# A change to a kernel

A Trainium2 kernel in raw Bass. Each change is traced through the code before it is run; then its result is given, and at the end why.

## The inputs

From the reference program:

~~~python
D_MODEL = 1024
BATCH = 1
SEQ = 256
DEPTH = 2
DEC_BATCH = 8
DEC_SEQ = 4
PAST_LEN = 2048
PAGE_SIZE = 128
N_A_LAYERS = DEPTH // 2
N_B_LAYERS = DEPTH - N_A_LAYERS
N_DENSE = (DEPTH + 1) // 2
N_MOE = DEPTH // 2
CONV_CH = D_MODEL
CONV_W = 31
HEAD_DIM = 64
N_HEADS = D_MODEL // HEAD_DIM
N_KV_HEADS = 4
GROUP = N_HEADS // N_KV_HEADS
WINDOW = 128
BLOCK = WINDOW
NUM_BUCKETS = 32
MAX_DISTANCE = 128
D_FF = 2816
N_EXPERTS = 8
TOP_K = 2
D_FF_EXPERT = 3584
EPS = 1e-6
kernel_name = 'yoco_conformer_swa_sink_moe_step'
_drawn_inputs = setup_inputs
def setup_inputs(seed: int = 0) -> dict:
    key = jax.random.key(seed)
    ks = iter(jax.random.split(key, 40))
    def nrm(shape, scale):
        return jax.random.normal(next(ks), shape, jnp.float32) * scale
    def gain(shape):
        return 1.0 + nrm(shape, 0.02)
    HD = N_HEADS * HEAD_DIM
    return {
        'x_prompt': nrm((BATCH, SEQ, D_MODEL), 1.0),
        'x_sample': nrm((DEC_BATCH, DEC_SEQ, D_MODEL), 1.0),
        'state_conv': nrm((N_A_LAYERS, DEC_BATCH, CONV_W - 1, CONV_CH), 0.5),
        'cache_k_win': nrm((DEC_BATCH, WINDOW, N_KV_HEADS, HEAD_DIM), 1.0),
        'cache_v_win': nrm((DEC_BATCH, WINDOW, N_KV_HEADS, HEAD_DIM), 1.0),
        'g_conv_norm': gain((N_A_LAYERS, D_MODEL)),
        'w_pw1': nrm((N_A_LAYERS, D_MODEL, 2 * CONV_CH), D_MODEL ** -0.5),
        'b_pw1': nrm((N_A_LAYERS, 2 * CONV_CH), 0.02),
        'w_dw': nrm((N_A_LAYERS, CONV_W, CONV_CH), CONV_W ** -0.5),
        'b_dw': nrm((N_A_LAYERS, CONV_CH), 0.02),
        'g_ln': gain((N_A_LAYERS, CONV_CH)),
        'b_ln': nrm((N_A_LAYERS, CONV_CH), 0.02),
        'w_pw2': nrm((N_A_LAYERS, CONV_CH, D_MODEL), CONV_CH ** -0.5),
        'b_pw2': nrm((N_A_LAYERS, D_MODEL), 0.02),
        'g_kv_norm': gain((D_MODEL,)),
        'w_kv': nrm((D_MODEL, 2 * N_KV_HEADS * HEAD_DIM), D_MODEL ** -0.5),
        'g_k_norm': gain((HEAD_DIM,)),
        'g_attn_norm': gain((N_B_LAYERS, D_MODEL)),
        'w_q': nrm((N_B_LAYERS, D_MODEL, HD), D_MODEL ** -0.5),
        'g_q_norm': gain((N_B_LAYERS, HEAD_DIM)),
        'sinks': nrm((N_B_LAYERS, N_HEADS), 1.0),
        'w_o': nrm((N_B_LAYERS, HD, D_MODEL), HD ** -0.5),
        'rel_bias': nrm((NUM_BUCKETS, N_HEADS), 0.5),
        'g_ffn_norm': gain((N_DENSE, D_MODEL)),
        'w_gate': nrm((N_DENSE, D_MODEL, D_FF), D_MODEL ** -0.5),
        'w_up': nrm((N_DENSE, D_MODEL, D_FF), D_MODEL ** -0.5),
        'w_down': nrm((N_DENSE, D_FF, D_MODEL), D_FF ** -0.5),
        'g_moe_norm': gain((N_MOE, D_MODEL)),
        'w_router': nrm((N_MOE, D_MODEL, N_EXPERTS), D_MODEL ** -0.5),
        'w_e_gate': nrm((N_MOE, N_EXPERTS, D_MODEL, D_FF_EXPERT), D_MODEL ** -0.5),
        'w_e_up': nrm((N_MOE, N_EXPERTS, D_MODEL, D_FF_EXPERT), D_MODEL ** -0.5),
        'w_e_down': nrm((N_MOE, N_EXPERTS, D_FF_EXPERT, D_MODEL), D_FF_EXPERT ** -0.5),
    }
def setup_inputs(seed=0):
    import zlib
    import numpy as np
    out = dict(_drawn_inputs(seed))
    spreads = {}
    factors = {'g_kv_norm': 8.09,
     'g_attn_norm': 27.073,
     'g_q_norm': 35.761,
     'sinks': 18.446,
     'g_ffn_norm': 3.633,
     'b_ln': 2.754,
     'g_moe_norm': 8.0}
    for name, (base, spread) in spreads.items():
        noise = np.random.default_rng([zlib.crc32(name.encode()), seed]).standard_normal(out[name].shape)
        drawn = base * np.exp(spread * noise) if base else spread * noise
        out[name] = __import__('jax').numpy.asarray(drawn.astype(out[name].dtype))
    for name, factor in factors.items():
        out[name] = (out[name] * factor).astype(out[name].dtype)
    return out
~~~

## The kernel

This version passes the check below. Parts that the changes do not touch are left out, as marked.

~~~python
from contextlib import ExitStack
import numpy as np
import concourse.bass as bass
from concourse import mybir
F32 = mybir.dt.float32
F32R = mybir.dt.float32r
I32 = mybir.dt.int32
ALU = mybir.AluOpType
ACT = mybir.ActivationFunctionType
AX = mybir.AxisListType
P = 128
D = 1024
KT_D = D // P
SEQ, NB, DS = 256, 8, 4
NS = NB * DS
T = SEQ + NS
TT = [(0, 128), (128, 128), (256, NS)]
CW = 31
HD, NH, NKV, GR = 64, 16, 4, 4
WIN = 128
FF, FE, NE, TOP_K = 2816, 3584, 8, 2
FT = FF // P
FH = FT // 2
EPS = 1e-6
MASKED = -1e30
UNIT = 2048
BPU = UNIT // P
CH = 256
NCH = FE // CH
UPE = 3 * NCH
LAND, RING = 6, 4
RAW = 4
SLOTS = 128
PASSES = -(-T // SLOTS)
GATES_AT = KT_D + 2
NOT_HERE = 4096.0
PE_CONV = 3
POOL_CONV = 1
DVE_CONV = KT_D - PE_CONV
TAPS_BETWEEN = 6
TAPS = 8
GROUPS = [range(a, min(a + TAPS, CW)) for a in range(0, CW, TAPS)]
DOWN_UNITS = -(-KT_D * FH // BPU)
U_PW1 = 0
U_PW2 = U_PW1 + KT_D
U_GU = [U_PW2 + KT_D // 2, 0]
U_DOWN = [U_GU[0] + FH, 0]
U_GU[1] = U_DOWN[0] + DOWN_UNITS
U_DOWN[1] = U_GU[1] + FH
U_K = U_DOWN[1] + DOWN_UNITS
U_V = U_K + 1
U_Q = U_V + 1
U_O = U_Q + KT_D // 2
DENSE = U_O + KT_D // 2
DOWN_LAST = KT_D * FH - BPU * (DOWN_UNITS - 1)
VEC = {}
# ... lines 57 to 62 left out
NVEC = _at
CON = {}
# ... lines 65 to 69 left out
NCON = _at
NREL = 33
RLEN = 384
def build(nc, io):
    with ExitStack() as ctx:
        def sb(name, shape, dt=F32, stack=ctx):
            return stack.enter_context(nc.sbuf_tensor(name, shape, dt))
        def sem(name):
            return ctx.enter_context(nc.semaphore(name))
        bank = [ctx.enter_context(nc.psum_tensor(f"bank{i}", [P, 512], F32)) for i in range(8)]
        STAT, MEAN = bank[7], bank[6]
# ... lines 81 to 83 left out
        X = sb("X", [P, KT_D, T])
# ... lines 85 to 93 left out
        def phase(*tensors):
            phases[0] += 1
            with ExitStack() as stack:
                return [sb(f"{n}_{phases[0]}", s, dt, stack) for n, s, dt in tensors]
# ... lines 98 to 113 left out
        bias, S, pT, SS, bias_o = phase(
            *attn, ("bias", [P, 2, GR, 2 * P], F32), ("S", [P, 2, GR * 2 * P], F32),
            ("pT", [P, 2, 512], F32), ("SS", [P, 4, WIN + NS], F32), ("bias_o", [P, 4, NB, DS], F32))[8:]
        raw_flat = raw[:].rearrange("p a t -> p (a t)")
        QZ = raw_flat[:, 0:16 * 64].rearrange("p (n b r) -> p n b r", n=2, b=NB)
        bias_c = raw_flat[:, 1024:1024 + WIN]
        bias_n = small[:, 0, 28:28 + DS]
        r_tok = small[:, 1, 28:31]
        pTc = sq[:].rearrange("p a t -> p (a t)")[:, 0:512]
        pTn = stats[:].rearrange("p a t -> p (a t)")[0:NS, 0:512]
        moe = [("d_hi0", [P, UNIT], F32R), ("d_hi1", [P, UNIT], F32R),
               ("d_lo0", [P, UNIT], F32R), ("d_lo1", [P, UNIT], F32R),
               ("oe_hi", [SLOTS, D], F32R), ("oe_lo", [SLOTS, D], F32R), ("pick", [P, 3, SLOTS], F32),
               ("PT", [SLOTS, T], F32R), ("tok", [P, 3, 2], F32), ("slot_row", [SLOTS, 1], I32),
               ("slot_gate", [SLOTS, 1], F32), ("slot_of", [P, 3, PASSES * NE + 1], F32),
               ("gate_of", [P, 3, PASSES * NE + 1], F32), ("lg", [P, 6, 3, NE], F32), ("rt", [P, 3], F32),
               ("cmp", [P, 2, 3, NE, NE], F32), ("top", [P, 16], F32), ("trips", [1, 2], I32)]
        (d_hi0, d_hi1, d_lo0, d_lo1, oe_hi, oe_lo, pick, PT, tok, slot_row, slot_gate, slot_of, gate_of, lg, rt,
         cmp_, top, trips, xe_hi, xe_lo, xt, silu_g, he, heT_hi, heT_lo) = phase(
            *moe, ("xe_hi", [P, D], F32R), ("xe_lo", [P, D], F32R), ("xt", [SLOTS, D], F32),
            ("silu_g", [P, CH], F32), ("he", [SLOTS, CH], F32), ("heT_hi", [P, CH], F32R), ("heT_lo", [P, CH], F32R))
        Hm, H_tok, zero_row = phase(*moe, ("Hm", [P, KT_D, T], F32), ("H_tok", [P, 3, D], F32),
                                    ("zero_row", [1, D], F32))[-3:]
        d_hi, d_lo = [d_hi0, d_hi1], [d_lo0, d_lo1]
        def v(name, k=0, n=1):
            a = VEC[name][0] + k
            return vec[:, a:a + n]
        def c(name):
            return con[:, CON[name][0]:CON[name][1]]
        ident = c("ident")
# ... lines 144 to 172 left out
        in_bias = [sem("in_bias0"), sem("in_bias1")]
        sc_done, s_ready, nm_ready, es_arg, p_ready, pn_ready = (
            sem(n) for n in ("sc_done", "s_ready", "nm_ready", "es_arg", "p_ready", "pn_ready"))
        pT_done, pT_ready, pv_done, o_hi_ready, o_ready = (
            sem(n) for n in ("pT_done", "pT_ready", "pv_done", "o_hi_ready", "o_ready"))
        kq_copied = sem("kq_copied")
        qz_zero, kq_scaled, rt_done, rt_ready = (sem(n) for n in ("qz_zero", "kq_scaled", "rt_done", "rt_ready"))
        qz_ready, kc_ready, in_bias_s = sem("qz_ready"), sem("kc_ready"), sem("in_bias_s")
        wo_done, x_attn = sem("wo_done"), sem("x_attn")
        hm_ready, lg_done, lg_ready, htok_done, htok_ready, ex_ready, sel_ready, pos_done, route_ready = (
            sem(n) for n in ("hm_ready", "lg_done", "lg_ready", "htok_done", "htok_ready", "ex_ready",
                             "sel_ready", "pos_done", "route_ready"))
        h_stored, rt_inverse, htok_scaled, rows_placed, rows_ready, gates_ready, xt_ready, oe_hi_ready, zero_made, pick_zero, zero_stored, rows_seen = (
            sem(n) for n in ("h_stored", "rt_inverse", "htok_scaled", "rows_placed", "rows_ready", "gates_ready",
                             "xt_ready", "oe_hi_ready", "zero_made", "pick_zero",
                             "zero_stored", "rows_seen"))
        P_ready, gathered, xe_hi_ready, xe_ready, PT_done, PT_ready = (
            sem(n) for n in ("P_ready", "gathered", "xe_hi_ready", "xe_ready", "PT_done", "PT_ready"))
        esilu_ready, he_ready, heT_done, heT_hi_ready, heT_ready = (
            sem(n) for n in ("esilu_ready", "he_ready", "heT_done", "heT_hi_ready", "heT_ready"))
        oe_ready, y_done, y_added = (
            sem(n) for n in ("oe_ready", "y_done", "y_added"))
        stored, conv_stored, kv_stored = sem("stored"), sem("conv_stored"), sem("kv_stored")
        STEPS = [(0, 0), (0, 1), (1, 0), (1, 1), None, (2, 0), (2, 1), (3, 0), (3, 1)]
        TURNS = [0]
        for _step in STEPS:
            TURNS.append(TURNS[-1] + (2 if _step is None else _step[1] + 1))
        owner = [i for i in range(len(STEPS)) for _ in range(TURNS[i + 1] - TURNS[i])]
        OUT_STEPS = [i for i, _step in enumerate(STEPS) if _step is None or _step[0] % 2 == 1]
        FIRST_UNITS = [(0, 0), (0, 1), (1, 0), (1, 1)]
        def sample_out(rows, ng, i):
            return bank[6][rows, 256 * ng:256 * ng + 256].rearrange("p (b i g t) -> p i g b t", b=NB, i=2, g=GR)[:, i]
        def sample_rows(dst, rows, ng):
            return dst[rows, GR * ng:GR * ng + GR, SEQ:T].rearrange("p g (b t) -> p g b t", b=NB)
        def h_number(a, k):
            return KT_D * a + k if a < 3 else 3 * KT_D + 2 * k + (a - 3)
        def toeplitz(head, n_heads, rows, first, cols):
            per_head = P * RLEN
            return bass.AP(tensor=io["rel_rows"].tensor, offset=head * per_head + first,
                           ap=[[RLEN - 1, rows], [per_head, n_heads], [1, cols]])
        h_rows = nc.dram_tensor("h_rows", [T + 1, D], F32, kind="Internal").ap()
        block = ctx.enter_context(nc.Block())
        @block.sync
        def _(sp):
# ... lines 217 to 246 left out
            for half in range(2):
                sp.wait_ge(y_added, n_trips * KT_D + 4 * (half + 1))
                sp.dma_start(io["y"][:, 4 * half:4 * half + 4, :], X[:, 4 * half:4 * half + 4, :]).then_inc(stored, 16)
            sp.wait_ge(stored, 32)
# ... lines 251 to 253 left out
        def _(pe):
            def mm3(out, w, x, start, stop):
                pe.matmul(out, w[0], x[0], start=start, stop=False)
                pe.matmul(out, w[0], x[1], start=False, stop=False)
                return pe.matmul(out, w[1], x[0], start=False, stop=stop)
            def wblock(n, i):
                a, b = i * P, (i + 1) * P
                return w_hi[n % RING][:, a:b], w_lo[n % RING][:, a:b]
            def H(k, a=0, b=T):
                return H_hi[:, k, a:b], H_lo[:, k, a:b]
            def G(k):
                return G_hi[:, k, :], G_lo[:, k, :]
            def wait_h(a, k):
                m = h_number(a, k)
                pe.wait_ge(h_ready[m % 2], m // 2 + 1)
            def mean_part(q, k):
                pe.wait_ge(sq_ready, KT_D * q + k + 1)
                pe.matmul(STAT[:, 0:T], c("mean_d"), sq[:, k % 2, :], start=(k == 0),
                          stop=(k == KT_D - 1)).then_inc(sq_summed, 1)
# ... lines 273 to 378 left out
            def head_mean(i):
                pe.wait_ge(kq_sq, i + 1)
                if i >= 2:
                    pe.wait_ge(kq_sd, i - 1)
                pe.matmul(bank[4 + i % 2][:, 0:T], c("mean_head"), sq[:, i % 2, :], start=True,
                          stop=True).then_inc(kq_ms, 1)
# ... lines 385 to 496 left out
            def route_sums(k):
                pe.wait_ge(sq_ready, KT_D * 4 + k + 1)
                pe.wait_ge(hm_ready, k + 1)
                if k == 0:
                    pe.wait_ge(pick_zero, 1)
                    pe.matmul(STAT[:, 0:32], ident, pick[:, 0, 0:32], start=True, stop=False)
                for i, (t0, nt) in enumerate(TT):
# ... lines 504 to 509 left out
                if k == KT_D - 1:
                    pe.matmul(STAT[:, 0:32], ident, pick[:, 0, 0:32], start=False, stop=True).then_inc(lg_done, 1)
            def to_tokens(k):
                if k >= 4:
                    pe.wait_ge(htok_ready, 3)
                for i, (t0, nt) in enumerate(TT):
                    last = pe.transpose(bank[4 + i][0:nt, P * (k % 4):P * (k % 4) + P], Hm[:, k, t0:t0 + nt], ident)
                if k % 4 == 3:
                    last.then_inc(htok_done, 1)
# ... lines 519 to 543 left out
                    m = TT[j][1]
                    pe.matmul(STAT[0:nt, 32 + NE * i:32 + NE * i + NE], (c("before") if j == i else c("ones"))[0:m, 0:nt],
                              sel[0:m, j, :], start=(j == 0), stop=(j == i))
            for j in range(3):
                m = TT[j][1]
                last = pe.matmul(STAT[:, 64:64 + NE], c("ones")[0:m, :], sel[0:m, j, :], start=(j == 0), stop=(j == 2))
            last.then_inc(pos_done, 1)
            def gather(trip, h):
                pe.wait_ge(xt_ready, 16 * (trip + 1))
                for k in range(4):
                    last = pe.transpose(bank[4 + h][:, P * k:P * k + P], xt[:, (4 * h + k) * P:(4 * h + k + 1) * P], ident)
                last.then_inc(gathered, 1)
            def slot_rows(out):
                for j, (t0, nt) in enumerate(TT):
                    last = pe.matmul(out[:, 0:2], pick[0:nt, j, :], tok[0:nt, j, :], start=(j == 0), stop=(j == 2))
                last.then_inc(rows_placed, 1)
            def turn_picks():
                for j, (t0, nt) in enumerate(TT):
                    last = pe.transpose(bank[7][:, t0:t0 + nt], pick[0:nt, j, :], ident[0:nt, 0:nt])
                last.then_inc(PT_done, 1)
            pe.wait_ge(P_ready, 1)
            slot_rows(bank[0])
            pe.wait_ge(htok_ready, 6)
            gather(0, 0)
            gather(0, 1)
            pe.wait_ge(route_ready, 1)
            n_trips = pe.value_load(trips[0:1, 1:2], min_val=NE, max_val=PASSES * NE)
            def back(trip, k, out=bank[7], banks=1):
                pe.wait_ge(oe_ready, trip * 2 + 2)
                pe.wait_ge(PT_ready, trip + 1)
                if k >= banks:
                    pe.wait_ge(y_added, trip * KT_D + (k - banks + 1))
                if banks == 1 and k == 0:
                    pe.wait_ge(gates_ready, trip + 1)
                pe.matmul(out[:, 0:T], oe_hi[:, P * k:P * k + P], PT[:, :], start=True, stop=False)
                pe.matmul(out[:, 0:T], oe_lo[:, P * k:P * k + P], PT[:, :], start=False, stop=True).then_inc(y_done, 1)
            with pe.Fori(0, n_trips) as trip:
                def gate_up(ch, h):
                    n = DENSE + 2 * ch + h
                    pe.wait_ge(split, trip * (2 * NCH) + n + 1)
                    for k in range(4):
                        kk = 4 * h + k
                        last = mm3(bank[ch % 2][:, :], (xe_hi[:, kk * P:kk * P + P], xe_lo[:, kk * P:kk * P + P]),
                                   (w_hi[n % RING][:, 512 * k:512 * k + 512], w_lo[n % RING][:, 512 * k:512 * k + 512]),
                                   kk == 0, kk == KT_D - 1)
                    last.then_inc(used, 1)
                def turn(ch):
                    pe.wait_ge(he_ready, trip * NCH + ch + 1)
                    for k in range(2):
                        last = pe.transpose(bank[6][:, P * k:P * k + P], he[:, P * k:P * k + P], ident)
                    last.then_inc(heT_done, 1)
                def down(ch):
                    pe.wait_ge(heT_ready, trip * NCH + ch + 1)
                    if ch == 0:
                        pe.wait_ge(oe_ready, trip * 2 + 2)
                    pe.wait_ge(d_split, trip * NCH + ch + 1 + 2)
                    for h in range(2):
                        for k in range(2):
                            a = D * k + 512 * h
                            last = mm3(bank[2 + h][:, :], (heT_hi[:, P * k:P * k + P], heT_lo[:, P * k:P * k + P]),
                                       (d_hi[ch % 2][:, a:a + 512], d_lo[ch % 2][:, a:a + 512]),
                                       ch == 0 and k == 0, ch == NCH - 1 and k == 1)
                    last.then_inc(d_used, 1)
                pe.wait_ge(xe_ready, trip * 2 + 1)
                gate_up(0, 0)
                pe.wait_ge(xe_ready, trip * 2 + 2)
                gate_up(0, 1)
                for ch in range(NCH):
                    if ch + 1 < NCH:
                        gate_up(ch + 1, 0)
                        turn(ch)
                        gate_up(ch + 1, 1)
                    else:
                        with pe.If(trip < n_trips - 1):
                            gather(trip + 1, 0)
                        turn(ch)
                        with pe.If(trip < n_trips - 1):
                            gather(trip + 1, 1)
                    down(ch)
                    if 1 <= ch <= KT_D:
                        back(trip, ch - 1)
                    if ch == GATES_AT:
                        pe.wait_ge(y_added, trip * KT_D + KT_D)
                        turn_picks()
                    if ch == GATES_AT + 1:
                        with pe.If(trip < n_trips - 1):
                            pe.wait_ge(P_ready, trip + 2)
                            pe.wait_ge(PT_ready, trip + 2)
                            slot_rows(bank[7])
            for k in range(KT_D):
                back(n_trips, k, bank[4 + k % 4], 4)
        @block.scalar
        def _(act):
            act.dma_start(con[:], io["con"]).then_inc(in_con, 16)
            act.dma_start(vec[:], io["vec"]).then_inc(in_vec, 16)
            n_hi = 0
            def hi_to(m):
                nonlocal n_hi
                while n_hi < min(m, DENSE):
                    n = n_hi
                    act.wait_ge(landed[n % LAND], 16 * (n // LAND + 1))
                    if n >= RING:
                        act.wait_ge(used, n - RING + 1)
                    cols = DOWN_LAST * P if n in (U_DOWN[0] + DOWN_UNITS - 1, U_DOWN[1] + DOWN_UNITS - 1) else UNIT
                    act.copy(w_hi[n % RING][:, 0:cols], land[n % LAND][:, 0:cols]).then_inc(hi_done, 1)
                    n_hi += 1
            def square(q, src, k):
                if KT_D * q + k >= 2:
                    act.wait_ge(sq_summed, KT_D * q + k - 1)
                act.activation(sq[:, k % 2, :], src[:, k, :], ACT.Square).then_inc(sq_ready, 1)
            def root(q):
                act.wait_ge(sq_summed, KT_D * (q + 1))
                act.activation(sd[:], STAT[:, 0:T], ACT.Sqrt, bias=c("eps")).then_inc(sd_ready, 1)
            def h_hi(a, k, dst):
                m = h_number(a, k)
                act.wait_ge(raw_ready, m + 1)
                act.copy(dst[:, k, :], raw[:, m % RAW, :]).then_inc(h_hi_ready, 1)
            for k in range(KT_D):
                act.wait_ge(in_x[k // 2], 16)
# ... lines 663 to 669 left out
            def tap(w):
                act.wait_ge(u_ready, 1)
                x, scale = Up[:, 0, w:w + SEQ], w_dw[:, 0, w:w + 1]
                if w == 0:
                    act.activation(C[:, 0, 0:SEQ], x, ACT.Identity, scale=scale, bias=v("b_dw", 0)).then_inc(tap_ready, 1)
                else:
                    if w > 4:
                        act.wait_ge(tap_added, w - 4)
                    act.activation(prod[:, w % 4, :], x, ACT.Identity, scale=scale).then_inc(tap_ready, 1)
# ... lines 679 to 718 left out
            for half in range(2):
                for i in range(FH):
# ... lines 721 to 725 left out
                    if half == 1:
                        act.wait_ge(down_done, KT_D)
                    act.copy(A_hi[:, f % (FH + 1), :], raw[:, f % RAW, :]).then_inc(a_hi_ready, 1)
                for d in range(KT_D):
                    hi_to(U_DOWN[half] + min(DOWN_UNITS, FH * d // BPU) + RING)
# ... lines 731 to 741 left out
            def head_copy(i):
                act.wait_ge(kq_done, i + 1)
                act.copy(K[:, i, :] if i < 2 else Q[:, i - 2, :], bank[i if i < 2 else (i - 2) % 4][:, 0:T]).then_inc(kq_copied, 1)
            def head_square(i):
                src = K[:, i, :] if i < 2 else Q[:, i - 2, :]
                act.wait_ge(kq_scaled, i + 1)
                if i >= 2:
                    act.wait_ge(kq_ms, i - 1)
                act.activation(sq[:, i % 2, :], src, ACT.Square).then_inc(kq_sq, 1)
            def head_root(i):
                act.wait_ge(kq_ms, i + 1)
                if i >= 2:
                    act.wait_ge(kq_ready, i - 1)
                act.activation(raw[:, 2 + i % 2, :], bank[4 + i % 2][:, 0:T], ACT.Sqrt, bias=c("eps")).then_inc(kq_sd, 1)
# ... lines 756 to 764 left out
            act.copy(r_tok[:, 0:2], bank[6][:, 0:2])
            act.copy(r_tok[0:NS, 2:3], bank[6][0:NS, 2:3]).then_inc(rt_ready, 1)
            act.wait_ge(rt_ready, 1)
            for i, (t0, nt) in enumerate(TT):
# ... lines 769 to 813 left out
            for s in range(len(STEPS)):
# ... lines 815 to 820 left out
                for m in range(TURNS[s], TURNS[s + 1]):
# ... lines 822 to 824 left out
                    if STEPS[s] is not None:
                        act.copy(pT[:, m % 2, :], bank[4 + m % 2][:, :]).then_inc(pT_ready, 1)
                    elif m == TURNS[s]:
                        act.copy(pTc, bank[4 + m % 2][:, :]).then_inc(pT_ready, 1)
                    else:
                        act.copy(pTn, bank[4 + m % 2][0:NS, :]).then_inc(pT_ready, 1)
                if s == 0:
                    act.wait_ge(kq_ready, 2 + KT_D)
# ... lines 833 to 839 left out
            def expert_hi(trip, ch, j):
                u = 3 * ch + j
                act.wait_ge(landed[(DENSE + u) % LAND], trip * (16 * UPE // LAND) + 16 * ((DENSE + u) // LAND + 1))
                if j < 2:
                    n = DENSE + 2 * ch + j
                    act.wait_ge(used, trip * (2 * NCH) + n - RING + 1)
                    act.copy(w_hi[n % RING][:], land[(DENSE + u) % LAND][:]).then_inc(hi_done, 1)
                else:
                    act.wait_ge(d_used, trip * NCH + ch + 1)
                    act.copy(d_hi[ch % 2][:], land[(DENSE + u) % LAND][:]).then_inc(d_hi_done, 1)
            def h_tok(h):
                if h == 0:
                    act.wait_ge(kv_stored, 80)
                act.wait_ge(htok_done, h + 1)
                if h == 1:
                    act.wait_ge(rt_inverse, 1)
                for i, (t0, nt) in enumerate(TT):
                    if h == 0:
                        act.copy(H_tok[0:nt, i, 0:512], bank[4 + i][0:nt, :]).then_inc(htok_ready, 1)
                    else:
                        act.activation(H_tok[0:nt, i, 512:1024], bank[4 + i][0:nt, :], ACT.Identity,
                                       scale=rt[0:nt, i:i + 1]).then_inc(htok_ready, 1)
            for k in range(KT_D):
                act.wait_ge(x_attn, k + 1)
# ... lines 864 to 868 left out
            act.wait_ge(lg_done, 1)
            act.activation(rt[:], STAT[:, 0:3], ACT.Sqrt, bias=c("eps")).then_inc(sd_ready, 1)
            act.wait_ge(lg_ready, 1)
            act.activation(lg[:, 2], lg[:, 3], ACT.Exp).then_inc(ex_ready, 1)
            h_tok(1)
            act.wait_ge(htok_scaled, 3)
            act.wait_ge(htok_ready, 6)
            for i, (t0, nt) in enumerate(TT):
                act.dma_start(h_rows[t0:t0 + nt, :], H_tok[0:nt, i, :]).then_inc(h_stored, 16)
            expert_hi(0, *FIRST_UNITS[3])
            expert_hi(0, 0, 2)
            expert_hi(0, 1, 2)
            act.wait_ge(route_ready, 1)
            n_trips = act.value_load(trips[0:1, 1:2], min_val=NE, max_val=PASSES * NE)
            def xe_split(first, h):
                act.wait_ge(gathered, first + h + 1)
                act.copy(xe_hi[:, 512 * h:512 * h + 512], bank[4 + h][:, :]).then_inc(xe_hi_ready, 1)
            xe_split(0, 0)
            xe_split(0, 1)
            with act.Fori(0, n_trips) as trip:
                for ch in range(NCH):
                    act.wait_ge(used, trip * (2 * NCH) + DENSE + 2 * ch + 2)
                    act.activation(silu_g[:], bank[ch % 2][:, 0:CH], ACT.Silu).then_inc(esilu_ready, 1)
                    if ch == GATES_AT + 1:
                        act.wait_ge(PT_done, trip + 1)
                        act.copy(PT[:, :], bank[7][:, 0:T]).then_inc(PT_ready, 1)
                    if 2 <= ch + 1 < NCH:
                        expert_hi(trip, ch + 1, 2)
                    elif ch + 1 == NCH:
                        with act.If(trip < n_trips - 1):
                            xe_split((trip + 1) * 2, 0)
                    act.wait_ge(heT_done, trip * NCH + ch + 1)
                    act.wait_ge(d_used, trip * NCH + ch + 2)
                    act.copy(heT_hi[:], bank[6][:, 0:CH]).then_inc(heT_hi_ready, 1)
                    if ch + 2 < NCH:
                        expert_hi(trip, ch + 2, 0)
                        expert_hi(trip, ch + 2, 1)
                    elif ch + 2 == NCH:
# ... lines 907 to 915 left out
                act.wait_ge(d_used, trip * NCH + NCH + 2)
                act.wait_ge(gates_ready, trip + 1)
                for h in range(2):
                    act.activation(oe_hi[:, 512 * h:512 * h + 512], bank[2 + h][:, :], ACT.Identity,
                                   scale=slot_gate[:, 0:1]).then_inc(oe_hi_ready, 1)
                with act.If(trip < n_trips - 1):
                    expert_hi(trip, NCH + 1, 2)
        @block.vector
        def _(dve):
            count = [0]
            def seq(ins):
                count[0] += 1
                ins.then_inc(dve_seq, 1)
                dve.wait_ge(dve_seq, count[0])
            n_lo = 0
            def lo_to(m):
                nonlocal n_lo
                while n_lo < min(m, DENSE):
                    n = n_lo
                    cols = DOWN_LAST * P if n in (U_DOWN[0] + DOWN_UNITS - 1, U_DOWN[1] + DOWN_UNITS - 1) else UNIT
                    dve.wait_ge(hi_done, n + 1)
                    dve.tensor_tensor(w_lo[n % RING][:, 0:cols], land[n % LAND][:, 0:cols],
                                      w_hi[n % RING][:, 0:cols].bitcast(F32), ALU.subtract).then_inc(split, 1)
                    n_lo += 1
            def inverse_root(q):
                dve.wait_ge(sd_ready, q + 1)
                dve.reciprocal(rr[:], sd[:]).then_inc(rr_ready, 1)
                dve.wait_ge(rr_ready, q + 1)
            def h_lo_odd(a, k, hi, lo):
                m = h_number(a, k)
                dve.wait_ge(h_hi_ready, m + 1)
                dve.tensor_tensor(lo[:, k, :], raw[:, m % RAW, :], hi[:, k, :].bitcast(F32),
                                  ALU.subtract).then_inc(h_ready[1], 1)
            def gained(a, gain, k):
                m = h_number(a, k)
                dve.wait_ge(h_ready[m % 2], m // 2 - 1)
                dve.tensor_scalar(raw[:, m % RAW, :], X[:, k, :], v(gain, k), None, ALU.mult).then_inc(raw_ready, 1)
            seq(dve.memset(Up[:, :, 0:CW - 1], 0.0))
            dve.wait_ge(in_vec, 16)
# ... lines 955 to 957 left out
            for k in range(KT_D):
# ... lines 959 to 961 left out
                dve.scalar_tensor_tensor(out=raw[:, m % RAW, :], in0=X[:, k, :], scalar=v("g_conv", k), in1=rr[:],
                                         op0=ALU.mult, op1=ALU.mult).then_inc(raw_ready, 1)
                if k % 2 and k >= 3:
                    h_lo_odd(0, k - 2, H_hi, H_lo)
# ... lines 966 to 968 left out
            def tap(j, w):
# ... lines 970 to 985 left out
                if w == CW - 1:
                    dve.wait_ge(dve_seq, count[0])
                    dve.tensor_tensor(C[:, j, 0:SEQ], C[:, j, 0:SEQ], odd[:], ALU.add).then_inc(c_ready, 1)
            def sample_conv(j):
                out = C[:, j, SEQ:T]
                dve.wait_ge(win_ready, j + 1)
                seq(dve.tensor_reduce(out.rearrange("p (b t) -> p b t", b=NB), win[:], AX.X, ALU.add))
                dve.tensor_scalar(out, out, v("b_dw", j), None, ALU.add).then_inc(cs_ready, 1)
            taps = [(j, w) for j in range(POOL_CONV, DVE_CONV) for w in range(CW)]
            dve.wait_ge(in_state, 16)
            dve.wait_ge(in_dw, 16)
            for j in range(KT_D):
# ... lines 998 to 1004 left out
                dve.scalar_tensor_tensor(out=Up[:, j, CW - 1:CW - 1 + SEQ], in0=bank[2 * (j % 2)][:, 0:SEQ],
                                         scalar=v("b_a", j), in1=gate_s[:, j % 2, 0:SEQ],
                                         op0=ALU.add, op1=ALU.mult).then_inc(u_ready, 1)
                if j == 1:
                    dve.wait_ge(rel_sum, 1)
# ... lines 1010 to 1084 left out
            def head_norm(i, out, gain):
                dve.wait_ge(kq_sd, i + 1)
                seq(dve.reciprocal(raw[:, i % 2, :], raw[:, 2 + i % 2, :]))
                dve.scalar_tensor_tensor(out=out, in0=out, scalar=gain, in1=raw[:, i % 2, :],
                                         op0=ALU.mult, op1=ALU.mult).then_inc(kq_ready, 1)
# ... lines 1090 to 1102 left out
            def soft_args(s):
                sm = small[:, s % 2, :]
                dve.wait_ge(sc_done, s + 1)
                if STEPS[s] is None:
# ... lines 1107 to 1118 left out
                    seq(dve.tensor_scalar(sm[:, 0:4], sm[:, 0:4], v("sink_row"), None, ALU.max))
                    dve.tensor_scalar(sm[:, 4:8], sm[:, 0:4], -1.0, None, ALU.mult).then_inc(nm_ready, 1)
                    dve.wait_ge(nm_ready, s + 1)
                    dve.tensor_scalar(sm[:, 12:16], sm[:, 4:8], v("sink_row"), None, ALU.add).then_inc(es_arg, 1)
                    return
                n, b = STEPS[s]
# ... lines 1125 to 1138 left out
                seq(dve.tensor_tensor(sm[:, 0:4], sm[:, 0:4], v("sinks", GR * n, GR), ALU.max))
                dve.tensor_scalar(sm[:, 4:8], sm[:, 0:4], -1.0, None, ALU.mult).then_inc(nm_ready, 1)
                dve.tensor_tensor(sm[:, 12:16], v("sinks", GR * n, GR), sm[:, 0:4],
                                  ALU.subtract).then_inc(es_arg, 1)
# ... lines 1143 to 1183 left out
            def expert_lo(trip, ch, j):
                n, slot = DENSE + 2 * ch + j, (DENSE + 3 * ch + j) % LAND
                dve.wait_ge(hi_done, trip * (2 * NCH) + n + 1)
                dve.tensor_tensor(w_lo[n % RING][:], land[slot][:], w_hi[n % RING][:].bitcast(F32),
                                  ALU.subtract).then_inc(split, 1)
            dve.wait_ge(kv_stored, 80)
            dve.memset(oe_hi[:].bitcast(F32), 0.0).then_inc(oe_ready, 1)
            dve.memset(oe_lo[:].bitcast(F32), 0.0).then_inc(oe_ready, 1)
            dve.memset(pick[:], 0.0).then_inc(pick_zero, 1)
            dve.memset(PT[:].bitcast(F32), 0.0).then_inc(PT_ready, 1)
            dve.memset(zero_row[:], 0.0).then_inc(zero_made, 1)
            seq(dve.tensor_reduce(top[:, 13:14], c("before"), AX.X, ALU.add))
            for i, (t0, nt) in enumerate(TT):
                dve.tensor_scalar(tok[:, i, 0:1], top[:, 13:14], float(T - t0 - (P - 1)), None, ALU.add)
            for d in range(KT_D):
                dve.wait_ge(wo_done, d + 1)
                dve.tensor_tensor(X[:, d, :], bank[d % 4][:, 0:T], X[:, d, :], ALU.add).then_inc(x_attn, 1)
                dve.wait_ge(x_attn, d + 1)
                dve.tensor_scalar(Hm[:, d, :], X[:, d, :], v("g_moe", d), None, ALU.mult).then_inc(hm_ready, 1)
                if d % 2 and d < KT_D - 1:
                    expert_lo(0, *FIRST_UNITS[d // 2])
            LG, SEL, EX, DIFF, TMP, COMB = (lg[:, i] for i in range(6))
            dve.wait_ge(sd_ready, 5)
            dve.reciprocal(rt[:], rt[:]).then_inc(rt_inverse, 1)
            dve.wait_ge(rt_inverse, 1)
            dve.wait_ge(lg_done, 1)
            seq(dve.tensor_tensor(LG, STAT[:, 8:8 + 3 * NE].rearrange("p (i e) -> p i e", i=3),
# ... lines 1211 to 1231 left out
            dve.tensor_tensor(TMP[:, 0:2, :], TMP[:, 0:2, :], STAT[:, 32:32 + 2 * NE].rearrange("p (i e) -> p i e", i=2), ALU.add)
            seq(dve.tensor_tensor(TMP[0:NS, 2, :], TMP[0:NS, 2, :], STAT[0:NS, 32 + 2 * NE:32 + 3 * NE], ALU.add))
            for p in range(PASSES):
                dve.tensor_copy(gate_of[:, :, NE * p:NE * p + NE], COMB)
                last = dve.tensor_scalar(slot_of[:, :, NE * p:NE * p + NE], TMP, -float(SLOTS * p), None, ALU.add)
            seq(last)
            def place(t):
                dve.tensor_copy(tok[:, :, 1:2], gate_of[:, :, bass.ds(t, 1)])
                for i, (t0, nt) in enumerate(TT):
                    last = dve.tensor_scalar(pick[0:nt, i, :], c("iota")[0:nt, :], slot_of[0:nt, i, bass.ds(t, 1)],
                                             None, ALU.is_equal)
                last.then_inc(P_ready, 1)
            def slot_row_of(n, src):
                dve.wait_ge(rows_placed, n)
                dve.tensor_scalar(slot_row[:], src[:, 0:1], -1.0, float(T), ALU.mult, ALU.add).then_inc(rows_ready, 1)
            place(0)
            slot_row_of(1, bank[0])
            dve.tensor_copy(slot_gate[:], bank[0][:, 1:2]).then_inc(gates_ready, 1)
            seq(dve.tensor_reduce(top[:, 8:9], STAT[:, 64:64 + NE], AX.X, ALU.max))
            seq(dve.tensor_scalar(top[:, 9:10], top[:, 8:9], SLOTS + 0.5, 1.0, ALU.is_gt, ALU.add))
            seq(dve.tensor_scalar(top[:, 10:11], top[:, 8:9], 2 * SLOTS + 0.5, None, ALU.is_gt))
            seq(dve.tensor_tensor(top[:, 11:12], top[:, 9:10], top[:, 10:11], ALU.add))
            seq(dve.tensor_scalar(top[:, 12:13], top[:, 11:12], float(NE), None, ALU.mult))
            dve.tensor_copy(trips[0:1, 0:2], top[0:1, 11:13]).then_inc(route_ready, 1)
            dve.wait_ge(route_ready, 1)
            n_trips = dve.value_load(trips[0:1, 1:2], min_val=NE, max_val=PASSES * NE)
            def xe_rest(first, h):
                dve.wait_ge(xe_hi_ready, first + h + 1)
                dve.tensor_tensor(xe_lo[:, 512 * h:512 * h + 512], bank[4 + h][:, :],
                                  xe_hi[:, 512 * h:512 * h + 512].bitcast(F32), ALU.subtract).then_inc(xe_ready, 1)
            def add_back(trip, k, src=bank[7]):
                dve.wait_ge(y_done, trip * KT_D + k + 1)
                dve.tensor_tensor(X[:, k, :], src[:, 0:T], X[:, k, :], ALU.add).then_inc(y_added, 1)
            def expert_down_lo(trip, ch):
                slot = (DENSE + 3 * ch + 2) % LAND
                dve.wait_ge(d_hi_done, trip * NCH + ch + 1)
                dve.tensor_tensor(d_lo[ch % 2][:], land[slot][:], d_hi[ch % 2][:].bitcast(F32),
                                  ALU.subtract).then_inc(d_split, 1)
            expert_lo(0, *FIRST_UNITS[3])
            expert_down_lo(0, 0)
            xe_rest(0, 0)
            xe_rest(0, 1)
            expert_down_lo(0, 1)
            with dve.Fori(0, n_trips) as trip:
                for ch in range(NCH):
                    dve.wait_ge(esilu_ready, trip * NCH + ch + 1)
                    dve.tensor_tensor(he[:], silu_g[:], bank[ch % 2][:, CH:2 * CH], ALU.mult).then_inc(he_ready, 1)
                    if 2 <= ch + 1 < NCH:
                        expert_down_lo(trip, ch + 1)
                    if ch == GATES_AT + 1:
                        with dve.If(trip < n_trips - 1):
                            dve.wait_ge(PT_done, trip + 1)
                            place(trip + 1)
                    if ch == NCH - 1:
                        with dve.If(trip < n_trips - 1):
                            xe_rest((trip + 1) * 2, 0)
                    dve.wait_ge(heT_hi_ready, trip * NCH + ch + 1)
                    dve.tensor_tensor(heT_lo[:], bank[6][:, 0:CH], heT_hi[:].bitcast(F32),
                                      ALU.subtract).then_inc(heT_ready, 1)
                    if ch + 2 < NCH:
                        expert_lo(trip, ch + 2, 0)
                        expert_lo(trip, ch + 2, 1)
                    elif ch + 2 == NCH:
                        with dve.If(trip < n_trips - 1):
                            expert_lo(trip, ch + 2, 0)
                            expert_lo(trip, ch + 2, 1)
                    else:
                        with dve.If(trip < n_trips - 1):
                            xe_rest((trip + 1) * 2, 1)
                            expert_lo(trip, ch + 2, 0)
                            expert_down_lo(trip, NCH)
                            expert_lo(trip, ch + 2, 1)
                    if 1 <= ch <= KT_D:
                        add_back(trip, ch - 1)
                    if ch == GATES_AT + 2:
                        with dve.If(trip < n_trips - 1):
                            slot_row_of(trip + 2, bank[7])
                for h in range(2):
                    dve.wait_ge(oe_hi_ready, trip * 2 + h + 1)
                    dve.scalar_tensor_tensor(out=oe_lo[:, 512 * h:512 * h + 512], in0=bank[2 + h][:, :],
                                             scalar=slot_gate[:, 0:1], in1=oe_hi[:, 512 * h:512 * h + 512].bitcast(F32),
                                             op0=ALU.mult, op1=ALU.subtract).then_inc(oe_ready, 1)
                with dve.If(trip < n_trips - 1):
                    dve.wait_ge(oe_ready, trip * 2 + 4)
                    dve.tensor_copy(slot_gate[:], bank[7][:, 1:2]).then_inc(gates_ready, 1)
                    expert_down_lo(trip, NCH + 1)
            for k in range(KT_D):
                add_back(n_trips, k, bank[4 + k % 4])
        @block.gpsimd
        def _(pool):
            def h_lo_even(a, tiles, hi, lo):
                for k in tiles:
                    pool.wait_ge(h_hi_ready, h_number(a, k) + 1)
                    pool.tensor_tensor(lo[:, k, :], raw[:, h_number(a, k) % RAW, :], hi[:, k, :].bitcast(F32),
                                       ALU.subtract).then_inc(h_ready[0], 1)
            def diagonals(m):
                for g, taps in enumerate(GROUPS):
                    if m >= 1:
                        pool.wait_ge(diag_used, len(GROUPS) * (m - 1) + g + 1)
                    pool.tensor_tensor(diag[:, g, 0:len(taps), :],
                                       ident.unsqueeze(1).to_broadcast([P, len(taps), P]),
                                       w_dw[:, DVE_CONV + m, taps[0]:taps[-1] + 1].unsqueeze(2).to_broadcast(
                                           [P, len(taps), P]), ALU.mult).then_inc(diag_ready, 1)
            pool.dma_start(w_dw[:], io["w_dw"]).then_inc(in_dw, 16)
            pool.dma_start(relb[:], io["relb"]).then_inc(in_rel, 16)
# ... lines 1337 to 1343 left out
            def add_tap(w):
                pool.wait_ge(tap_ready, w + 1)
                if w >= 2:
                    pool.wait_ge(tap_added, w - 1)
                out = C[:, 0, 0:SEQ]
                pool.tensor_tensor(out, out, prod[:, w % 4, :], ALU.add).then_inc(cg_ready if w == CW - 1 else tap_added, 1)
            for j in range(KT_D):
                pool.wait_ge(u_ready, j + 1)
# ... lines 1352 to 1356 left out
                pool.tensor_tensor(win[:], windows, w_dw[:, j, :].unsqueeze(1).unsqueeze(1).to_broadcast(
                    [P, NB, DS, CW]), ALU.mult).then_inc(win_ready, 1)
                for w in range(max(4 * j, 1), min(4 * j + 4, CW)):
                    add_tap(w)
# ... lines 1361 to 1379 left out
            for i in range(2 + KT_D):
                dst = K[:, i, :] if i < 2 else Q[:, i - 2, :]
                pool.wait_ge(kq_copied, i + 1)
                pool.tensor_tensor(dst, dst, rr[:], ALU.mult).then_inc(kq_scaled, 1)
            pool.wait_ge(kq_ready, 2 + KT_D)
            pool.memset(QZ, 0.0).then_inc(qz_zero, 1)
# ... lines 1386 to 1400 left out
            def gather_rows(trip):
                pool.wait_ge(rows_ready, trip + 1)
                pool.sem_inc(rows_seen, 1)
                pool.indirect_dma_start(xt[:], None, h_rows[:, :],
                                        bass.IndirectOffsetOnAxis(ap=slot_row[:, 0:1], axis=0)).then_inc(xt_ready, 16)
            pool.sem_inc(d_split, 2)
            pool.wait_ge(zero_made, 1)
            pool.dma_start(h_rows[T:T + 1, :], zero_row[:]).then_inc(zero_stored, 16)
            pool.wait_ge(rt_inverse, 1)
            for i, (t0, nt) in enumerate(TT):
                pool.wait_ge(htok_ready, i + 1)
                pool.tensor_scalar(H_tok[0:nt, i, 0:512], H_tok[0:nt, i, 0:512], rt[0:nt, i:i + 1], None,
                                   ALU.mult).then_inc(htok_scaled, 1)
            pool.wait_ge(h_stored, 48)
            pool.wait_ge(zero_stored, 16)
            gather_rows(0)
            pool.wait_ge(route_ready, 1)
# ... lines 1418 to 1420 left out
def _t5_bucket(dist):
    n = np.maximum(dist, 0)
    exact = 16
    large = exact + (np.log(np.maximum(n, 1) / exact) / np.log(128 / exact) * (32 - exact)).astype(np.int32)
    return np.where(n < exact, n, np.minimum(large, 31)).astype(np.int32)
def _constants():
    con = np.zeros((P, NCON), np.float32)
    def put(name, a):
        lo, hi = CON[name]
        con[:, lo:hi] = a
# ... lines 1431 to 1448 left out
def _blocks(w):
    r, n = w.shape
    return w.reshape(r // P, P, n // P, P).transpose(0, 2, 1, 3)
def _layout(i):
    f = {k: np.asarray(a) for k, a in i.items()}
    ch = lambda a: a.reshape(KT_D, P).T
    x = np.concatenate([f["x_prompt"].reshape(SEQ, D), f["x_sample"].reshape(NS, D)])
    x = x.reshape(T, KT_D, P).transpose(2, 1, 0)
    parts = {
# ... lines 1458 to 1460 left out
        "g_moe": ch(f["g_moe_norm"]), "g_k": np.tile(f["g_k_norm"], 2)[:, None],
        "g_q": np.tile(f["g_q_norm"][0], 2)[:, None],
        "sink_row": np.tile(np.repeat(f["sinks"][0], DS), 2)[:, None],
        "sinks": np.tile(f["sinks"][0][None, :], (P, 1)),
# ... lines 1465 to 1504 left out
OUTS = {"y": [P, KT_D, T], "conv_p": [P, KT_D, CW - 1], "conv_s": [P, KT_D, NB, DS + CW - 1],
        "k_p": [P, 2, WIN], "k_s": [P, 2, NB, WIN + DS], "v_p": [WIN, 256], "v_s": [NB, WIN, 256]}
def kernel(**inputs):
# ... lines 1508 to 1511 left out
    io = {n[3:]: nc.dram_tensor(n, list(a.shape), F32, kind="ExternalInput").ap() for n, a in arrays.items()}
    for n, shape in OUTS.items():
        io[n] = nc.dram_tensor(f"out_{n}", shape, F32, kind="ExternalOutput").ap()
    io["rel_rows"] = nc.dram_tensor("rel_rows", [NH * P * RLEN], F32, kind="Internal").ap()
# ... lines 1516 to 1526 left out
~~~

## The check

Each version is built for the chip and then run in the instruction-level simulator with its race detector on. The run must end, and the outputs must be finite and agree with the reference within bounds. A version can fail by a data race, a semaphore race, a deadlock, NaN or inf, wrong values, a read of memory that it has not written, or a refusal by the build. The simulator fills memory that was never written with NaN and refuses most reads of bytes that still belong to an earlier tile. The race detector takes semaphore waits and drains, with what follows from them, as order. Queue order serves between TensorE's matmuls and transposes, except in the row-tile case below; on another engine it does not order a compute instruction's write after an earlier compute instruction's read, whatever the distance. It also counts as data races, when nothing orders them, two engines on one PSUM bank and 32-partition quadrant, reads included; two matmuls from different row tiles of one tiling mode into one bank and quadrant; and two Pool instructions in which different Q7 cores both read or both write the same 16 partitions, the cores being counted from each operand's start partition. A wait on an engine's compute instruction covers its earlier compute instructions. Most reads of SBUF or PSUM bytes last written under another tensor's name are refused, padding included.

## Change 1, to the kernel above

~~~diff
--- before.py
+++ after.py
@@ -32,7 +32,9 @@
 RAW = 4
 SLOTS = 128
 PASSES = -(-T // SLOTS)
-GATES_AT = KT_D + 2
+TURN_AT = 3
+SCATTER_AT = KT_D + 2
+ROWS_AT = 300
 NOT_HERE = 4096.0
 PE_CONV = 3
 POOL_CONV = 1
@@ -553,16 +555,17 @@
                 for k in range(4):
                     last = pe.transpose(bank[4 + h][:, P * k:P * k + P], xt[:, (4 * h + k) * P:(4 * h + k + 1) * P], ident)
                 last.then_inc(gathered, 1)
-            def slot_rows(out):
+            def slot_rows():
                 for j, (t0, nt) in enumerate(TT):
-                    last = pe.matmul(out[:, 0:2], pick[0:nt, j, :], tok[0:nt, j, :], start=(j == 0), stop=(j == 2))
+                    last = pe.matmul(bank[7][:, ROWS_AT:ROWS_AT + 2], pick[0:nt, j, :], tok[0:nt, j, :],
+                                     start=(j == 0), stop=(j == 2))
                 last.then_inc(rows_placed, 1)
             def turn_picks():
                 for j, (t0, nt) in enumerate(TT):
-                    last = pe.transpose(bank[7][:, t0:t0 + nt], pick[0:nt, j, :], ident[0:nt, 0:nt])
+                    last = pe.transpose(bank[4][:, t0:t0 + nt], pick[0:nt, j, :], ident[0:nt, 0:nt])
                 last.then_inc(PT_done, 1)
             pe.wait_ge(P_ready, 1)
-            slot_rows(bank[0])
+            slot_rows()
             pe.wait_ge(htok_ready, 6)
             gather(0, 0)
             gather(0, 1)
@@ -615,6 +618,7 @@
                         gate_up(ch + 1, 1)
                     else:
                         with pe.If(trip < n_trips - 1):
+                            pe.wait_ge(PT_ready, trip + 2)
                             gather(trip + 1, 0)
                         turn(ch)
                         with pe.If(trip < n_trips - 1):
@@ -622,14 +626,12 @@
                     down(ch)
                     if 1 <= ch <= KT_D:
                         back(trip, ch - 1)
-                    if ch == GATES_AT:
-                        pe.wait_ge(y_added, trip * KT_D + KT_D)
+                    if ch == TURN_AT:
                         turn_picks()
-                    if ch == GATES_AT + 1:
+                    if ch == TURN_AT + 3:
                         with pe.If(trip < n_trips - 1):
                             pe.wait_ge(P_ready, trip + 2)
-                            pe.wait_ge(PT_ready, trip + 2)
-                            slot_rows(bank[7])
+                            slot_rows()
             for k in range(KT_D):
                 back(n_trips, k, bank[4 + k % 4], 4)
         @block.scalar
@@ -889,9 +891,10 @@
                 for ch in range(NCH):
                     act.wait_ge(used, trip * (2 * NCH) + DENSE + 2 * ch + 2)
                     act.activation(silu_g[:], bank[ch % 2][:, 0:CH], ACT.Silu).then_inc(esilu_ready, 1)
-                    if ch == GATES_AT + 1:
+                    if ch == SCATTER_AT:
                         act.wait_ge(PT_done, trip + 1)
-                        act.copy(PT[:, :], bank[7][:, 0:T]).then_inc(PT_ready, 1)
+                        act.wait_ge(y_done, trip * KT_D + KT_D)
+                        act.copy(PT[:, :], bank[4][:, 0:T]).then_inc(PT_ready, 1)
                     if 2 <= ch + 1 < NCH:
                         expert_hi(trip, ch + 1, 2)
                     elif ch + 1 == NCH:
@@ -1241,12 +1244,12 @@
                     last = dve.tensor_scalar(pick[0:nt, i, :], c("iota")[0:nt, :], slot_of[0:nt, i, bass.ds(t, 1)],
                                              None, ALU.is_equal)
                 last.then_inc(P_ready, 1)
-            def slot_row_of(n, src):
+            def slot_row_of(n):
                 dve.wait_ge(rows_placed, n)
-                dve.tensor_scalar(slot_row[:], src[:, 0:1], -1.0, float(T), ALU.mult, ALU.add).then_inc(rows_ready, 1)
+                dve.tensor_scalar(slot_row[:], bank[7][:, ROWS_AT:ROWS_AT + 1], -1.0, float(T), ALU.mult, ALU.add).then_inc(rows_ready, 1)
             place(0)
-            slot_row_of(1, bank[0])
-            dve.tensor_copy(slot_gate[:], bank[0][:, 1:2]).then_inc(gates_ready, 1)
+            slot_row_of(1)
+            dve.tensor_copy(slot_gate[:], bank[7][:, ROWS_AT + 1:ROWS_AT + 2]).then_inc(gates_ready, 1)
             seq(dve.tensor_reduce(top[:, 8:9], STAT[:, 64:64 + NE], AX.X, ALU.max))
             seq(dve.tensor_scalar(top[:, 9:10], top[:, 8:9], SLOTS + 0.5, 1.0, ALU.is_gt, ALU.add))
             seq(dve.tensor_scalar(top[:, 10:11], top[:, 8:9], 2 * SLOTS + 0.5, None, ALU.is_gt))
@@ -1278,7 +1281,7 @@
                     dve.tensor_tensor(he[:], silu_g[:], bank[ch % 2][:, CH:2 * CH], ALU.mult).then_inc(he_ready, 1)
                     if 2 <= ch + 1 < NCH:
                         expert_down_lo(trip, ch + 1)
-                    if ch == GATES_AT + 1:
+                    if ch == TURN_AT + 1:
                         with dve.If(trip < n_trips - 1):
                             dve.wait_ge(PT_done, trip + 1)
                             place(trip + 1)
@@ -1303,9 +1306,9 @@
                             expert_lo(trip, ch + 2, 1)
                     if 1 <= ch <= KT_D:
                         add_back(trip, ch - 1)
-                    if ch == GATES_AT + 2:
+                    if ch == TURN_AT + 4:
                         with dve.If(trip < n_trips - 1):
-                            slot_row_of(trip + 2, bank[7])
+                            slot_row_of(trip + 2)
                 for h in range(2):
                     dve.wait_ge(oe_hi_ready, trip * 2 + h + 1)
                     dve.scalar_tensor_tensor(out=oe_lo[:, 512 * h:512 * h + 512], in0=bank[2 + h][:, :],
@@ -1313,7 +1316,7 @@
                                              op0=ALU.mult, op1=ALU.subtract).then_inc(oe_ready, 1)
                 with dve.If(trip < n_trips - 1):
                     dve.wait_ge(oe_ready, trip * 2 + 4)
-                    dve.tensor_copy(slot_gate[:], bank[7][:, 1:2]).then_inc(gates_ready, 1)
+                    dve.tensor_copy(slot_gate[:], bank[7][:, ROWS_AT + 1:ROWS_AT + 2]).then_inc(gates_ready, 1)
                     expert_down_lo(trip, NCH + 1)
             for k in range(KT_D):
                 add_back(n_trips, k, bank[4 + k % 4])
~~~

### Trace

1. Hunks in order.
- Constants: `GATES_AT` (10) goes; `TURN_AT = 3`, `SCATTER_AT = 10`, `ROWS_AT = 300` come. `NCH = 14`, `KT_D = 8`, `T = 288`.
- PE `slot_rows`: output moves to `bank[7][:, 300:302]`. `turn_picks` moves to `bank[4]`. The first `slot_rows` leaves `bank[0]` for `bank[7]`.
- PE last chunk: new `PT_ready >= trip + 2` before `gather(trip + 1, 0)`.
- PE loop: `turn_picks` at ch 3, its `y_added` wait removed; `slot_rows` at ch 6, its `PT_ready` wait removed.
- ACT: `PT` copy at ch 10 from `bank[4]`, new wait `y_done >= 8*trip + 8`.
- DVE: `slot_row_of` and both `slot_gate` copies read `bank[7]` columns 300 and 301; `place(trip + 1)` at ch 4; `slot_row_of(trip + 2)` at ch 7.

2. Operands. Columns 300:302 fit the 512 fp32 columns of a bank and lie clear of 0:288, which `back` writes. `STAT = bank[7]` uses columns up to 64:72 in the printed lines. No new memory, and the names are unchanged. The operands are legal: matmul into PSUM, DVE and ACT reads of PSUM.

3. Prologue: is the first `slot_rows()` kept apart from DVE reads of `STAT`? PE waits `P_ready >= 1`, raised by the last instruction of `place(0)`. That covers DVE's earlier reads of `STAT[:, 8:32]` and `STAT[:, 32:56]`. ACT's `Sqrt` of `STAT[:, 0:3]` raises `sd_ready`, which DVE waits for at 5 before that. The later `tensor_reduce(top[:, 8:9], STAT[:, 64:64 + NE], ...)` follows `dve.wait_ge(rows_placed, 1)` in `slot_row_of(1)`. The Trainium skill, "PSUM — Partial Sum Buffer", states that the first matmul of a group clears status bits over the bank and leaves data, so the counts in 64:72 survive `start=(j == 0)`. The prologue access is ordered.

4. Prologue against `back(0, 0)`, which writes `bank[7][:, 0:288]` at ch 1. It waits `gates_ready >= 1` and `oe_ready >= 2`. It also follows `turn(1)`, which waits `he_ready >= 2` from DVE's loop, later than every prologue read. That wait closes it.

5. `turn_picks` into `bank[4]` at ch 3. The last readers of `bank[4]` are ACT's `xe_split` and DVE's `xe_rest`; PE waited `xe_ready >= 2*trip + 2` at the top of the trip, and `xe_rest` follows `xe_hi_ready`. ACT's `PT` copy of the previous trip is covered by `back`'s `PT_ready >= trip + 1` at ch 1. `pick` was written by `place(trip)`, covered by `P_ready >= trip + 1` before the earlier `slot_rows`. All three are ordered.

6. `place(trip + 1)` at DVE ch 4 waits `PT_done >= trip + 1`. PE raises it at the end of its ch 3, needing `he_ready` for ch 3, `heT_ready` for ch 3, `split` up to unit (4, 1) from DVE ch 2, and `y_added >= 8*trip + 2` from `add_back(trip, 1)` at DVE ch 2. DVE reaches the wait after `esilu_ready` for ch 4, which needs `gate_up(4, 1)` from PE ch 3. No cycle forms, and `PT_done` also covers the earlier `slot_rows` reads of `pick` and `tok` on TensorE.

7. ACT's `PT` copy at ch 10. `y_done >= 8*trip + 8` is reached by `back(trip, 7)` at PE ch 8, the last reader of `PT`. It also follows `turn_picks`. The next write to `bank[4]` is `gather(trip + 1, 0)` behind the new `PT_ready >= trip + 2`: one from the memset plus one per trip, so 2 at trip 0. After the loop `back(n_trips, 0, bank[4], 4)` waits `PT_ready >= n_trips + 1`. This path holds.

8. `slot_rows` inside the loop, now between scatters. PE order in trip 0, which is not the last since `n_trips >= 8`:
- ch 6: `gate_up(7, 0)`, `turn(6)`, `gate_up(7, 1)`, `down(6)`, `back(0, 5)`, then `P_ready >= 2`, then `slot_rows()`.
- `back(0, 5)` waits `y_added >= 5`, writes `bank[7][:, 0:288]` and raises `y_done` to 6.
- DVE at the end of ch 6 runs `add_back(0, 5)`: `y_done >= 6`, then it reads `src[:, 0:T]` of `bank[7]` on all 128 partitions and raises `y_added` to 6.
- `slot_rows()` writes `bank[7][:, 300:302]` on 128 partitions.

Does any wait put these two in order? PE's waits before `slot_rows` reach DVE at: `P_ready >= 2` (ch 4), `y_added >= 5` (ch 5), `he_ready >= 7` and `heT_ready >= 7` (ch 6, both ahead of `add_back`), `d_split` for ch 6 (issued at ch 5), and `split` for unit (7, 1) (ch 5). None reaches `add_back(0, 5)`. In the other direction `add_back(0, 5)` waits only on `y_done >= 6`, raised before `slot_rows`; `rows_placed >= 2` is first waited for at DVE ch 7. The old code had `y_added >= trip * KT_D + KT_D` at ch 10 ahead of these writes, and that wait is removed. The Trainium skill, "PSUM — Partial Sum Buffer", says that two engines on one bank and quadrant collide even at different columns. TensorE's write and VectorE's read of bank 7 are unordered in trip 0.

9. `slot_row_of(2)` at DVE ch 7 reads `bank[7][:, 300:301]` after `add_back(0, 6)`, which raises `y_added` to 7. PE's `back(0, 7)` at ch 8 waits `y_added >= 7`, `he_ready >= 9` through `turn(8)` and `heT_ready >= 9` through `down(8)`. DVE's `he` instruction of ch 8 comes after `slot_row_of`, and a wait on it covers the earlier ones. This suspicion closes. `back(0, 6)` precedes it through `y_done >= 7`.

10. The write of `slot_row` at ch 7 against Pool's previous indirect DMA: PE waited `xt_ready >= 16*(trip + 1)` in `gather`, before `rows_placed`. The rewrite of `xt` by `gather_rows(trip + 1)` follows `rows_ready`, hence `rows_placed`, hence PE's `gather(trip, 1)`. The Pool loop is in lines left out.

11. The `slot_gate` copy at the end of a trip reads column 301. `back(trip, 6)` and `back(trip, 7)` use `start=True` on 0:288, which leaves the data at 300:302. The next `back(trip + 1, 0)` waits `gates_ready >= trip + 2`. Values and order are kept. The accumulation groups in bank 7 do not interleave, since each `back` pair ends before `slot_rows` starts.

12. Weighing. Steps 3 to 7 and 9 to 11 close, with no deadlock or wrong value found. Step 8 leaves a bank conflict: `slot_rows()` at PE ch 6 writes bank 7 while `add_back(trip, 5)` reads it, with no wait between them either way. It lacks ordering on every schedule and is met in trip 0. The forecast is a data race on PSUM bank 7.

Verdict before the run: it fails with a data race (chance of passing: 3 in 100).

### Result

The version failed with a data race.

~~~text
PsumBankConflict: PSUM bank conflict (core 0): DVE READ(bank7) and the earlier PE WRITE(bank7) both use PSUM bank 7, partitions 0-31, and nothing orders them: the earlier instruction is PE instruction #3362 and engine DVE is only synchronized with PE instructions through #3360.
Prior Instruction I-5132 :  PE Matmult out=[dt.float32@bank7_set+300:[[512, 128], [1, 2]]] in=[dt.float32@tok_5_set+2:[[6, 128], [1, 2]], dt.float32@pick_5_set+128:[[384, 128], [1, 128]]] start_tensor_calc=False stop_tensor_calc=False tile_size=(128, 128) tile_position=(0, 0) 
Current Instruction I-8149 : DVE TensorTensor wait:S[y_done]>=R[DVE_tmp_8146] out=[dt.float32@X_set+1440:[[2304, 128], [1, 288]]] in=[dt.float32@bank7_set:[[512, 128], [1, 288]], dt.float32@X_set+1440:[[2304, 128], [1, 288]]] op=AluOpType.add  update:S[y_added]++1
~~~

## Trying a fix

Step 8 found this fault. The message's PE write at `bank7_set+300` is the looped `slot_rows()`, and its DVE read is `add_back(trip, 5)`, with X offset 1440 = 5*288. PE must wait for `y_added` at `trip * KT_D + 6` before `slot_rows()`.

~~~diff
--- before.py
+++ after.py
@@ -632,4 +632,5 @@
                         with pe.If(trip < n_trips - 1):
                             pe.wait_ge(P_ready, trip + 2)
+                            pe.wait_ge(y_added, trip * KT_D + TURN_AT + 3)
                             slot_rows()
             for k in range(KT_D):
~~~

`y_added` reaches 8*trip + 6 only when `add_back(trip, 5)` has finished reading bank 7. That add needs `y_done` from `back(trip, 5)`, already issued, and the unit 8 splits, whose `used` counts PE has already raised, so no cycle appears. `back(trip, 6)` needed the same count one chunk later. The remaining risk is the left-out Pool loop, which now moves earlier in the trip; it weighs little. Chance of passing: 88 in 100.

The patched version passed the check.

The run confirms that one wait orders `add_back(trip, 5)` before `slot_rows()`; the patched version was not run on a chip. It cures the fault and waits for no later add than bank 7 needs. It gives up the overlap of that add with `slot_rows()` and with what PE issues next. Bank 5 is idle at ch 6, but the gate would need saving before `gather(trip + 1, 1)`. The forecast's risk around the Pool loop rested on left-out lines; the check found no fault there.

## Why change 1 failed

The rule is in the Trainium skill, "PSUM — Partial Sum Buffer": two engines on one bank and quadrant collide even at disjoint columns. A chip would be harmed when the two overlap: the run ends with status 1004 and the colliding read can return wrong data. The first kernel also ran `slot_rows(bank[7])` in the loop, but at ch 11, behind the ch 10 wait for all eight adds of the trip, which the change removed.

The trace in hindsight. Step 8 decided it: it listed PE's waits before `slot_rows()` and found none reaching `add_back(0, 5)`. The failing run confirms that pair.

Steps 6 and 9 hold. Step 6 counts `y_added >= 8*trip + 2` from `back(trip, 2)`, where `k - banks + 1 = 2`.

Step 2 is false where it says that the printed lines use `STAT` only up to columns 64:72: `mean_part` writes `STAT[:, 0:T]` and `root` reads it, columns 0:288. Its conclusion stands, since 300:302 lie clear of those too.

Step 3 rested partly on left-out lines of `route_sums` and the routing, and step 10 named the left-out Pool loop. The first run stopped at the conflict. The patched version keeps columns 300 and 301 in bank 7 and passed, which agrees with steps 9 and 11.

To carry over. When a TensorE write is moved to another point of a loop, or into spare columns of a PSUM bank in use, list every other engine's access to that bank and quadrant around the new point and find a wait that orders each one. Disjoint columns do not keep two engines apart.
